# A change to a kernel

A Trainium2 kernel in raw Bass. Each change is traced through the code before it is run; then its result is given, and at the end why.

## The inputs

From the reference program:

~~~python
D_MODEL = 1024
BATCH = 1
SEQ = 512
DEPTH = 1
GRID_W = 64
CTX_LEN = 256
N_MIXERS = 4
D_FF = 4 * D_MODEL
N_MOD = 6
EPS = 1e-6
CONV_W = 3
HG_HEAD_DIM = 128
HG_HEADS = D_MODEL // HG_HEAD_DIM
HG_CHUNK = 32
S5_GROUP = 16
S5_GROUPS = D_MODEL // S5_GROUP
S5_STATE = 64
S5_DT_MIN = 1e-3
S5_DT_MAX = 1e-1
NA_HEADS = 16
NA_HEAD_DIM = D_MODEL // NA_HEADS
NA_ROWS = 8
NA_COLS = 16
NA_STRIP = 2 * NA_COLS
DEPTH_2 = 2
N_ATTN_HEADS = 8
HEAD_DIM = D_MODEL // 16
ATTN_DIM = N_ATTN_HEADS * HEAD_DIM
Q_BLOCK = 128
FORGET_BIAS_MEAN = 3.0
POOL_WINDOWS = (2, 4, 8, 16)
N_POOL_GROUPS = len(POOL_WINDOWS)
POOL_GROUP_DIM = D_MODEL // 8
POOL_DIM = N_POOL_GROUPS * POOL_GROUP_DIM
EVEN_IN_DIM = 3 * ATTN_DIM + N_ATTN_HEADS + POOL_DIM
EVEN_MIX_DIM = ATTN_DIM + POOL_DIM
CONV_DIM = D_MODEL
CONV_WIDTH = 31
D_FF_2 = 2816
FFN_CONV_WIDTH = 3
N_EVEN = (DEPTH_2 + 1) // 2
N_ODD = DEPTH_2 // 2
_drawn_inputs = setup_inputs
def setup_inputs(seed=0):
    out = dict(first_inputs(seed))
    for name, value in second_inputs(seed + 1).items():
        if name != "x":
            out[name + "_2"] = value
    return out
def setup_inputs(seed=0):
    import zlib
    import numpy as np
    out = dict(_drawn_inputs(seed))
    spreads = {}
    factors = {'norm_gains': 3.136,
     'even_q_norm_g_2': 6.268,
     'even_k_norm_g_2': 4.957,
     'odd_dw_b_2': 3.386,
     'odd_ln_b_2': 6.951,
     'ffn_conv_b_2': 3.341,
     'odd_norm_g_2': 3.405,
     'odd_ln_g_2': 3.218}
    for name, (base, spread) in spreads.items():
        noise = np.random.default_rng([zlib.crc32(name.encode()), seed]).standard_normal(out[name].shape)
        drawn = base * np.exp(spread * noise) if base else spread * noise
        out[name] = jnp.asarray(drawn.astype(out[name].dtype))
    for name, factor in factors.items():
        out[name] = (out[name] * factor).astype(out[name].dtype)
    return out
~~~

## The kernel

This version passes the check below. Parts that the changes do not touch are left out, as marked.

~~~python
from contextlib import ExitStack
import concourse.bass as bass
from concourse import mybir
F32 = mybir.dt.float32
F32R = mybir.dt.float32r
ALU = mybir.AluOpType
ACT = mybir.ActivationFunctionType
AX = mybir.AxisListType
ds = bass.ds
P = 128
T = 512
TB = T // P
D = 1024
DC = D // P
# ... lines 15 to 31 left out
UW = 256
# ... lines 33 to 35 left out
U_EVEN = U_MLP + 32
U_EOUT = U_EVEN + 8
U_PW1 = U_EOUT + 4 + 34
# ... lines 39 to 57 left out
S_EPS, S_BF, S_CS, S_MOD, S_DUMP = 0, 1, 2, 10, 58
# ... lines 59 to 66 left out
def halves(u, n):
    return u * 2 + (n - 2 * FIRST)
# ... lines 69 to 84 left out
def roots(stat, half=1):
# ... lines 86 to 97 left out
def program(nc, i, out):
    ctx = ExitStack()
    with ctx:
        base = (nc.sbuf_base + 63) // 64 * 64
        def at(name, kib, shape, dt=F32):
            return nc.alloc_sbuf_tensor_at(name, shape, dt, offset=base + int(kib * 1024))
        def sem(name):
            return ctx.enter_context(nc.semaphore(name))
# ... lines 106 to 113 left out
        WH_3 = at("WH_3", 64, [P, 8, UW], F32R)
        WL_3 = at("WL_3", 72, [P, 8, UW], F32R)
# ... lines 116 to 118 left out
        RAW = at("RAW", 80, [P, 2, 8, UW])
        WH = at("WH", 96, [P, 2, 8, UW], F32R)
        WL = at("WL", 112, [P, 2, 8, UW], F32R)
        Y = at("Y", 128, [P, DC, T])
        XROW = at("XROW", 128, [P, TB, D])
        ARAW_2 = at("ARAW_2", 156.5, [P, 2, 8, UW])
# ... lines 125 to 138 left out
        ARAW = at("ARAW", 172.5, [P, 2, 8, UW])
# ... lines 140 to 146 left out
        PRD = at("PRD", 64, [P, RING, T])
        SQS = at("SQS", 76, [P, T])
        WP = at("WP", 184.625, [P, 4, P])
# ... lines 150 to 155 stand in the diff
        PR = at("PR", 180.625, [P, 2, T])
        PT = at("PT", 188.625, [P, 2, T])
        TA = at("TA", 188.5, [P, 2, T])
# ... lines 159 to 178 left out
        def sc_(k, n=1):
            return small[:, k:k + n]
        s_raw = [sem("unit_loaded_even"), sem("unit_loaded_odd")]
        s_gate = [sem("gate_columns_loaded_even"), sem("gate_columns_loaded_odd")]
        s_hi, s_lo = sem("half_unit_hi"), sem("half_unit_lo")
        s_raw0 = [None] + [sem(f"first_pieces_loaded_{i}") for i in range(1, 4)]
        s_hi0, s_lo0 = sem("first_piece_hi"), sem("first_piece_lo")
        s_mm, s_ev = sem("unit_multiplied"), sem("unit_banks_emptied")
# ... lines 187 to 207 left out
        sp_g = sem("unscaled_split_hi")
        s_rt, s_rc, s_vr = sem("root_turned"), sem("root_columns"), sem("last_v_rows")
        s_pn, e_g = sem("postnorm_scaled"), sem("logit_scaled")
# ... lines 211 to 217 stand in the diff
        e_u, e_w = sem("pool_input"), sem("window_step")
        s_wp, e_mx, s_pm, e_ph = sem("pool_w"), sem("pool_mixed"), sem("pool_product"), sem("pool_hi")
        q_p, q_h, q_l = (sem("qk_" + x) for x in ("scaled", "hi", "lo"))
# ... lines 221 to 246 left out
        def first_unit(u, i):
            k = slice(2 * i, 2 * i + 2)
            if u < 2:
                return RAW[:, 1 - u, k, :], WH[:, 1 - u, k, :], WL[:, 1 - u, k, :]
            return RAW_3[:, k, :], WH_3[:, k, :], WL_3[:, k, :]
        def wview(name, layer=0):
            return i[name][layer].rearrange("(k p) n -> p k n", p=P)
        @block.sync
        def _(sp):
            def load(u, j, w, c0, k0=0, kn=8):
                if isinstance(u, int) and u < FIRST + 2:
                    sp.wait_ge(s_lo0, pieces(3, u - FIRST))
                else:
                    sp.wait_ge(s_lo, halves(u - 2, 2))
                sp.dma_start(RAW[:, j, 0:kn, :], w[:, k0:k0 + kn, ds(c0, UW)]).then_inc(s_raw[j], 16)
            def load_mod(a):
                if a == 9:
                    sp.wait_ge(s_ap, 3)
                else:
                    sp.wait_ge(s_ad, 3 if a == 8 else a - 5)
                sp.dma_start(ARAW[:, a % 2], ada[:, :, a * UW:a * UW + UW]).then_inc(s_ar[a % 2], 16)
            def load_first_mod(i, part):
                a = (4 + i, i)[part]
                if i >= 2:
                    sp.wait_ge((s_ad, s_ap)[part], i - 1)
                dst, done = ((ARAW, s_ar), (ARAW_2, s_ar2))[i % 2]
                sp.dma_start(dst[:, part], ada[:, :, a * UW:a * UW + UW]).then_inc(done[part], 16)
# ... lines 274 to 280 left out
            def rows(name, ap, n):
                t, r = ROWS[name]
                sp.dma_start(VROW[r:r + n, t, :], ap).then_inc(s_vin if t else s_vin0, 16)
# ... lines 284 to 291 left out
            for b in range(TB):
                sp.dma_start(XROW[:, b, :], i["x"][0, b * P:b * P + P, :]).then_inc(s_xin[b], 16)
# ... lines 294 to 319 left out
            sp.dma_start(small[0:8, S_BF:S_BF + 1], i["even_b_f_2"].rearrange("a h -> h a")).then_inc(s_vin2, 16)
# ... lines 321 to 334 left out
            for g in range(4):
                if g == 3:
                    sp.wait_ge(s_ad, 20)
                    sp.dma_start(FRAW[:, :, :], ein[:, :, 1536:1536 + P]).then_inc(s_fw, 16)
                    sp.dma_start(WP[:, :, :], i["even_w_pool_2"][0].rearrange("g c d -> c g d")).then_inc(s_wp, 16)
# ... lines 340 to 349 left out
            eout = wview("even_w_out_2")
            def load_head(h):
                slot, tile, rows = h % SLOTS, h // 2, slice(h % 2 * DH, h % 2 * DH + DH)
                part, place = slot // 2, slot % 2
                sp.wait_ge(q_l, (3, 4, 7, 8)[tile])
                if h == 0:
                    sp.wait_ge(e_c, 13)
                    sp.wait_ge(s_zero, 3)
                if h == 2:
                    sp.wait_ge(s_mm, U_EVEN + 8)
                if h >= SLOTS:
                    sp.wait_ge(a_s, 4 * (h - SLOTS) + 4)
                for dst, src in ((QHL[part][0:DH, place, :], QKH[rows, tile, :]),
# ... lines 363 to 369 left out
                    sp.dma_start(dst.bitcast(F32), src.bitcast(F32)).then_inc(s_hd[slot], 16)
                if 2 <= h < SLOTS:
                    for dst, src in ((QR[1][DH + 2:DH + 4, place, :], QR[0][DH + 2:DH + 4, place, :]),
                                     (KR[1][DH:DH + 2, place, :], KR[0][DH:DH + 2, place, :])):
                        sp.dma_start(dst.bitcast(F32), src.bitcast(F32)).then_inc(s_hd[slot], 16)
            load(U_EOUT, 0, eout, 0)
            load_head(0)
            load_head(1)
            load(U_EOUT + 1, 1, eout, UW)
            load_head(2)
            load_head(3)
            load_head(4)
            load_head(5)
            load(U_EOUT + 2, 0, eout, 2 * UW)
# ... lines 384 to 405 stand in the diff
            with sp.Fori(0, 2) as it:
                for j in range(2):
                    load(it * 2 + (U_PW2 + j), j, pw2, it * (2 * UW) + j * UW)
            feed_forward(1)
            rows_out = out[0].rearrange("(b p) d -> p b d", p=P)
            for n in range(3):
                sp.wait_ge(s_yc, 2 * n + 4)
                sp.dma_start(rows_out[:, :, n * UW:n * UW + UW], XROW[:, :, n * UW:n * UW + UW]).then_inc(s_out, 16)
            for b in range(TB):
                sp.wait_ge(s_ya, b + 1)
                sp.dma_start(out[0, b * P:b * P + P, 3 * UW:D], XROW[:, b, 3 * UW:D]).then_inc(s_out, 16)
            sp.wait_ge(s_out, 16 * (3 + TB))
        @block.gpsimd
        def _(pool):
            for m, v in ((IDENT, 0.0), (ONES, 1.0), (BD, 0.0), (MASK, 0.0)):
                pool.memset(m[:, :].bitcast(F32), v).then_inc(s_const0, 1)
            pool.memset(sc_(S_EPS), EPS).then_inc(s_const, 1)
# ... lines 423 to 436 left out
            pool.tensor_tensor(SHP[:, :, :], ARAW[:, 1, :, P:UW], sc_(S_CS, 8)[:, :, None].to_broadcast([P, 8, P]), ALU.mult
                               ).then_inc(s_sh, 1)
            for n, half in enumerate((4, 2, 1)):
# ... lines 440 to 454 left out
            pool.wait_ge(s_mm, U_MLP + 32)
# ... lines 456 to 478 left out
            def add_scaled(n):
                for k in range(1, TAPS_ADD[n]):
                    before = added_tap(n, k)
                    if n < DC - 2 and k == ADDS_AHEAD[n] + 1:
                        pool.wait_ge(s_lo, halves(U_PW1 + n + 3, 2))
# ... lines 484 to 512 left out
        def _(act):
            def hi_half(u, j, half, kn=8):
                if half == 0:
                    act.wait_ge(s_mm, u - 2 if isinstance(u, int) and u < FIRST + 2 else u - 1)
                    act.wait_ge(s_raw[j], u * 8 - (16, 8)[j])
                    if isinstance(u, int) and U_PW1 <= u < U_PW2:
                        act.wait_ge(s_gate[j], (u - U_PW1 - j) * 8 + 16)
                a, b = (0, 4) if half == 0 else (4, kn)
                act.activation(WH[:, j, a:b, :], RAW[:, j, a:b, :], ACT.Copy).then_inc(s_hi, 1)
# ... lines 522 to 532 left out
            def rms(stat, scale, bank=ST_BANK):
                act.wait_ge(s_ss, roots(stat))
                act.activation(R[:, :], PS_[:, bank, :], ACT.Ln, bias=sc_(S_EPS), scale=scale).then_inc(s_ln, 1)
                act.wait_ge(s_ln, roots(stat))
                act.activation(R[:, :], R[:, :], ACT.Exp, scale=-0.5).then_inc(s_r, 1)
            def split_shift(m, gs, sh, chunks=range(DC)):
                for c in chunks:
# ... lines 540 to 543 left out
                    act.activation(XH[:, c, :], TF[:, c % 2, :], ACT.Copy).then_inc(sp_h, 1)
            def first_hi(i, units=range(FIRST)):
                for u in units:
# ... lines 547 to 551 left out
                    act.activation(hi, raw, ACT.Copy).then_inc(s_hi0, 1)
            def root_of_rows():
# ... lines 554 to 561 left out
                act.activation(sc_(S_RR, TB), sc_(S_RS, TB), ACT.Ln, bias=sc_(S_EPS), scale=1.0 / D).then_inc(s_ln, 1)
# ... lines 563 to 566 left out
                for b in range(TB):
                    act.activation(TF[:, 1, b * P:b * P + P], IDENT[:, :].bitcast(F32), ACT.Copy, scale=sc_(S_RR + b)
# ... lines 569 to 574 left out
            def half_rms(half):
                n = roots(ST_X3, half)
                act.wait_ge(s_ss, n)
                act.activation(R[:, tokens(half)], PS_[:, HALF_BANKS[half], 0:TH], ACT.Ln, bias=sc_(S_EPS), scale=1.0 / D
                               ).then_inc(s_ln, 1)
                act.wait_ge(s_ln, n)
                act.activation(R[:, tokens(half)], R[:, tokens(half)], ACT.Exp, scale=-0.5).then_inc(s_r, 1)
            def split_half_pair(half, p):
                act.wait_ge(sp_t, 16 + 4 * half + p + 1)
# ... lines 584 to 589 stand in the diff
            act.wait_ge(s_ve, 1)
            act.activation(sc_(S_CS, 8), col("c", 0, 8), ACT.Silu).then_inc(s_cs, 1)
            act.preload_act_table_set(LN_EXP)
# ... lines 593 to 604 left out
            for u in range(12):
                v = split_in(u)
                if v is not None:
                    hi_half(v, v % 2, 0)
                step = u // 3
                if u % 3 == 1:
                    for c in range(2):
                        n = 2 * step + c
                        act.wait_ge(c_z, n + 1)
                        act.activation(TA[:, c, :], ZP[:, c, 1:T + 1], ACT.Copy, scale=col("sc_conv", 8 + n)
                                       ).then_inc(c_t, 1)
                if v is not None:
                    hi_half(v, v % 2, 1)
                if u == 2:
                    act.wait_ge(s_vt, 3)
                if u % 3 == 2:
                    for c in range(2):
                        n = 2 * step + c
                        act.wait_ge(c_g, n + 1)
                        act.activation(HH[:, n, :], TA[:, c, :], ACT.Copy).then_inc(c_h, 1)
# ... lines 625 to 667 left out
            act.wait_ge(s_fw, 16)
            act.activation(FH[:, :, :], FRAW[:, :, :], ACT.Copy).then_inc(s_fh, 1)
# ... lines 670 to 688 left out
            def tile_squares(m):
# ... lines 690 to 692 left out
                for n in (m, m + 1):
# ... lines 694 to 696 left out
                    act.activation(SQH[:, n % 2, :], SQT[:, QK_TILES[n], :], ACT.Copy).then_inc(e_hi, 1)
# ... lines 698 to 705 left out
            def scaled_hi(m):
                for n in (m, m + 1):
                    act.wait_ge(q_p, n + 1)
                    act.activation(QKH[:, QK_TILES[n], :], QK[:, QK_TILES[n], :], ACT.Copy).then_inc(q_h, 1)
            act.activation(BDR[:, :], BD[:, :], ACT.Copy).then_inc(e_bd, 1)
# ... lines 711 to 718 left out
            def turned_exponentials(k):
# ... lines 720 to 723 left out
                act.activation(PT[:, k % 2, 0:n], PS_[:, 4 + k % 2, 0:n], ACT.Copy).then_inc(a_tc, 1)
# ... lines 725 to 729 left out
            for s in range(4 * HEADS + 2):
                if s == 2:
                    act.wait_ge(s_rc, 1)
                    act.wait_ge(s_mm, U_EVEN + 8)
# ... lines 734 to 749 left out
            for c in range(4):
                act.wait_ge(a_ot, 4 * c + 4)
                act.activation(HH[:, c, :], PS_[:, 4 + c, :], ACT.Copy).then_inc(a_h, 1)
# ... lines 753 to 763 left out
            for u in range(U_EOUT, U_EOUT + 4):
                out_window(ST_F0, u, 2 * (u - U_EOUT), "ffn_norm", 0)
            rms(ST_F0, 1.0 / D)
            def turned_copy(nth, n):
                b = nth % 2 * 2
                act.wait_ge(s_yt, nth + 1)
                act.activation(XROW[:, b:b + 2, n * UW:n * UW + UW],
                               PS_[:, TURN_BANKS[nth % 4], :].rearrange("p (b n) -> p b n", b=2), ACT.Copy
                               ).then_inc(s_yc, 1)
            def feed_forward(layer, next_stat):
                u = U_FFN[layer]
                t0 = 4 * 11 * layer
                act.preload_act_table_set(SILU)
                for first, steps, kn in GROUPS:
                    with act.Fori(0, steps) as it:
                        for j, half in ((0, 0), (1, NG)):
                            hi_half(it * 2 + (u + 2 + j), j, 0)
                            for c in range(2):
# ... lines 782 to 785 left out
                                act.activation(TA[:, c, :], ZP[:, c, 2:T + 2], ACT.Identity,
                                               scale=col(f"fw{layer}2", it * 2 + (half + 2 * first + c)),
                                               bias=col(f"fb{layer}", it * 2 + (half + 2 * first + c))).then_inc(f_t, 1)
                            hi_half(it * 2 + (u + 2 + j), j, 1)
                            for c in range(2):
# ... lines 791 to 793 left out
                                else:
                                    act.wait_ge(f_p, it * 2 + (t0 // 2 + 2 * first + c + 1))
                                    act.activation(HH[:, ds(it * 2 + c, 1), :], TF[:, c:c + 1, :], ACT.Copy).then_inc(f_h, 1)
                    u += 2 * steps
                    last = first + steps == 11
                    if not last:
                        with act.Fori(0, 2) as it:
# ... lines 801 to 806 stand in the diff
                        else:
                            for half in range(2):
                                turned_copy(half, 3)
                        for v in range(u, u + (2 if next_stat is not None else 4)):
                            if v + 2 < U_END:
                                hi_half(v + 2, v % 2, 0)
                                hi_half(v + 2, v % 2, 1)
                            if next_stat is not None:
                                for c in range(2):
                                    n = 2 * (v - u) + c
# ... lines 817 to 826 stand in the diff
            split_half_pair(0, 1)
            square_half_pair(1)
            split_half_pair(0, 2)
# ... lines 830 to 838 stand in the diff
            def square_chunk(n):
                if n < 2:
                    act.wait_ge(g_z, n + 1)
# ... lines 842 to 848 left out
            def diagonals(n):
                if n >= 3:
                    act.wait_ge(g_m, n - 2)
                for k in range(TAPS_PE[n]):
                    act.activation(DG[:, n % 2, k, :], IDENT[:, :].bitcast(F32), ACT.Copy,
                                   scale=col("dw_w0", 8 * (TAPS - TAPS_PE[n] + k) + n)).then_inc(g_d, 1)
            for n in range(DC):
                j, single = n % 2, n == DC - 1
                if n == 2:
                    act.wait_ge(g_x, 1)
                    act.activation(C0H[:, :], CV[:, 0, :], ACT.Copy).then_inc(g_0, 1)
                act.wait_ge(s_mm, U_PW1 + n + 1)
                if n >= 2:
                    act.wait_ge(g_u, n - 1)
                act.activation(TF[:, j, :], PS_[:, 2 * j + 1, :], ACT.Sigmoid).then_inc(g_s, 1)
                if single:
# ... lines 865 to 872 stand in the diff
                    act.activation(PIVOT[:, :], PS_[:, TAP_BANKS[0][0], :], ACT.Copy).then_inc(g_c, 1)
                act.wait_ge(g_u, n + 1)
                for k in range(TAPS_ADD[n]):
# ... lines 876 to 878 left out
                    act.activation(PRD[:, before % RING, :] if k else CP[:, n, :], UPAD[:, n, tap:tap + T], ACT.Copy,
                                   scale=col("dw_w0", 8 * tap + n)).then_inc(g_p, 1)
                if single:
                    hi_half(U_PW1 + n + 2, j, 0)
                    hi_half(U_PW1 + n + 2, j, 1)
# ... lines 884 to 887 left out
                elif n == 5:
                    square_chunk(2)
                    square_chunk(3)
                elif n == 6:
# ... lines 892 to 897 left out
            act.activation(R[:, :], R[:, :], ACT.Ln, bias=sc_(S_EPS)).then_inc(n_l, 1)
# ... lines 899 to 901 left out
            for c in range(DC):
# ... lines 903 to 908 left out
                act.activation(HH[:, c, :], TF[:, c % 2, :], ACT.Copy).then_inc(n_h, 1)
# ... lines 910 to 918 left out
        def _(dve):
            tt, stt = dve.tensor_tensor, dve.scalar_tensor_tensor
            def lo_half(u, j, half, kn=8):
                dve.wait_ge(s_hi, halves(u, half + 1))
                a, b = (0, 4) if half == 0 else (4, kn)
                tt(WL[:, j, a:b, :], RAW[:, j, a:b, :], WH[:, j, a:b, :].bitcast(F32), ALU.subtract).then_inc(s_lo, 1)
# ... lines 925 to 952 left out
            def split(m, gs=None, gain=None, k=0):
# ... lines 954 to 958 left out
                for c in range(DC):
                    dve.wait_ge(sp_h, 8 * m + c + 1)
                    if gain is None:
                        tt(XL[:, c, :], TF[:, c % 2, :], XH[:, c, :].bitcast(F32), ALU.subtract).then_inc(s_x, 1)
                    else:
                        stt(XL[:, c, :], TA[:, c % 2, :], col(gain, k + c), XH[:, c, :].bitcast(F32), ALU.mult,
                            ALU.subtract).then_inc(s_x, 1)
# ... lines 966 to 969 left out
            def add_half_pair(half):
                if half == 0:
                    dve.wait_ge(h_mm, 2)
                else:
                    dve.wait_ge(s_mm, U_PW1)
                x = X[:, 6:8, tokens(half)]
                tt(x, PS_[:, 2 + half, :].rearrange("p (c t) -> p c t", c=2), x, ALU.add).then_inc(s_xu, 1)
                if half == 1:
                    dve.wait_ge(s_xu, 8 * ST_X3 + 8)
                    dve.tensor_copy(sc_(S_DUMP), sc_(S_EPS)).then_inc(s_ev, 1)
# ... lines 980 to 988 left out
            def lo_half_pair(half, p):
                for c in (2 * p, 2 * p + 1):
                    dve.wait_ge(sp_h, 16 + 8 * half + c + 1)
                    stt(XL[:, c, tokens(half)], TA[:, p % 2, in_pair(c)], col("odd_norm", c),
                        XH[:, c, tokens(half)].bitcast(F32), ALU.mult, ALU.subtract).then_inc((h_x, s_x)[half], 1)
# ... lines 994 to 1019 left out
            def residual_window(u, j, n, stat=None, dst=X, first=False, prep=True, gain=None, k=0):
                dve.wait_ge(s_mm, u + 1)
                for c in range(2):
# ... lines 1023 to 1027 left out
                    elif c == 1:
                        ins.then_inc(s_ev, 1)
                if stat is not None:
                    dve.wait_ge(s_xu, 8 * stat + n + 2)
                    dve.tensor_copy(sc_(S_DUMP), sc_(S_EPS)).then_inc(s_ev, 1)
# ... lines 1033 to 1222 left out
            for g in range(4):
                with dve.Fori(0, 2) as it:
                    for j in range(2):
# ... lines 1226 to 1230 left out
                        dve.tensor_copy(sc_(S_DUMP), sc_(S_EPS)).then_inc(s_ev, 1)
# ... lines 1232 to 1244 left out
            dve.wait_ge(s_fh, 1)
            tt(FL[:, :, :], FRAW[:, :, :], FH[:, :, :].bitcast(F32), ALU.subtract).then_inc(s_fl, 1)
# ... lines 1247 to 1253 left out
            dve.wait_ge(s_f, 1)
# ... lines 1255 to 1257 left out
            def log_decays():
                dve.wait_ge(e_a, 3)
                stt(TF[0:8, 1, :], CA[:, 1, 0:T], 0.0, CA[:, 0, 0:T], ALU.min, ALU.subtract).then_inc(e_c, 1)
# ... lines 1261 to 1275 left out
            def scaled_lo(m):
                for n in (m, m + 1):
                    t = QK_TILES[n]
                    dve.wait_ge(q_h, n + 1)
                    tt(QKL[:, t, :], QK[:, t, :], QKH[:, t, :].bitcast(F32), ALU.subtract).then_inc(q_l, 1)
            for p in range(8):
# ... lines 1282 to 1284 left out
                else:
                    dve.wait_ge(s_mm, u + 1)
                if p < 2:
# ... lines 1288 to 1291 left out
                    dve.tensor_copy(sc_(S_DUMP), sc_(S_EPS)).then_inc(s_ev, 1)
                    if p == 0:
                        log_decays()
                elif p < 6:
# ... lines 1296 to 1299 left out
                    dve.tensor_copy(sc_(S_DUMP), sc_(S_EPS)).then_inc(s_ev, 1)
                else:
# ... lines 1302 to 1309 left out
                    ins.then_inc(s_ev, 1)
# ... lines 1311 to 1327 left out
                if p == 2:
                    dve.wait_ge(s_f, 1)
# ... lines 1330 to 1334 left out
                    tt(CRB[:, 1, :], CA[:, 1, 256:256 + T], CRB[:, 0, :].bitcast(F32), ALU.subtract).then_inc(e_c, 1)
# ... lines 1336 to 1342 left out
            for s in range(4 * HEADS + 4):
# ... lines 1344 to 1358 left out
                if s % 4 == 0 and 12 <= s < 28:
                    g = s // 4 - 3
                    dve.wait_ge(e_ph, g + 1)
                    stt(HLP[:, POOL_TILES[g], :], PS_[:, POOL_BANK, :], col("pool_scale", g),
                        HHP[:, POOL_TILES[g], :].bitcast(F32), ALU.mult, ALU.subtract).then_inc(s_x, 1)
            for c in range(4):
                dve.wait_ge(a_h, c + 1)
                tt(HL[:, c, :], PS_[:, 4 + c, :], HH[:, c, :].bitcast(F32), ALU.subtract).then_inc(s_x, 1)
# ... lines 1367 to 1369 left out
            def feed_forward(layer, next_stat):
# ... lines 1371 to 1373 left out
                dve.wait_ge(s_r, roots((ST_F0, ST_F1)[layer]))
                for first, steps, kn in GROUPS:
                    with dve.Fori(0, steps) as it:
                        for j, half in ((0, 0), (1, NG)):
                            dve.wait_ge(s_mm, it * 2 + (u + 1 + j))
# ... lines 1379 to 1383 left out
                            lo_half(it * 2 + (u + 2 + j), j, 0)
                            dve.wait_ge(f_z, z + 2)
                            dve.tensor_copy(sc_(S_DUMP), sc_(S_EPS)).then_inc(s_ev, 1)
                            for tap in (1, 0):
                                for c in range(2):
# ... lines 1389 to 1393 left out
                                    stt(TA[:, c, :], ZP[:, c, tap:tap + T],
                                        col(f"fw{layer}{tap}", it * 2 + (half + 2 * first + c)), TA[:, c, :],
# ... lines 1396 to 1401 left out
                            lo_half(it * 2 + (u + 2 + j), j, 1)
                            if j == 1:
                                for c in range(2):
                                    n = it * 2 + c
                                    dve.wait_ge(f_h, it * 2 + (t0 // 2 + 2 * first + c + 1))
                                    tt(HL[:, ds(n, 1), :], TF[:, c:c + 1, :], HH[:, ds(n, 1), :].bitcast(F32),
                                       ALU.subtract).then_inc(s_h, 1)
                    u += 2 * steps
                    if first + steps < 11:
# ... lines 1411 to 1416 stand in the diff
                        for v in range(u, u + (2 if next_stat is not None else 3)):
                            residual_window(v, v % 2, 2 * (v - u), next_stat, prep=v + 2 < U_END)
# ... lines 1419 to 1427 stand in the diff
            add_half_pair(1)
            lo_half_pair(0, 1)
            scale_half_pair(0, 2)
# ... lines 1431 to 1435 left out
            lo_half_pair(1, 0)
            scale_half_pair(1, 2)
            lo_half_pair(1, 1)
# ... lines 1439 to 1446 stand in the diff
                dve.wait_ge(s_mm, U_PW1 + n + 1)
                dve.wait_ge(g_s, n + 1)
# ... lines 1449 to 1455 stand in the diff
                done, single = sum(TAPS_DVE[:n]), n == DC - 1
                a, b = (PS_[:, bank, :] for bank in TAP_BANKS[n % 2])
                for tap in range(TAPS_DVE[n]):
# ... lines 1459 to 1471 left out
                    elif tap >= 2:
# ... lines 1473 to 1486 left out
            lo_half(U_PW2 + 1, 1, 0)
            lo_half(U_PW2 + 1, 1, 1)
            dve.wait_ge(n_s, DC - POOL_SUMS - 1)
            dve.wait_ge(n_d, 1)
            stt(R[:, :], PS_[:, SQUARE_BANK, :], 1.0 / D, TF[:, 0, :], ALU.mult, ALU.subtract).then_inc(n_v, 1)
# ... lines 1492 to 1504 left out
            for c in range(DC):
# ... lines 1506 to 1508 left out
                tt(HL[:, c, :], TF[:, c % 2, :], HH[:, c, :].bitcast(F32), ALU.subtract).then_inc(s_x, 1)
# ... lines 1510 to 1516 left out
            for b in range(TB):
                dve.wait_ge(s_yr, b + 1)
                tt(XROW[:, b, 3 * UW:D], PS_[:, LAST_BANKS[b], 0:UW], XROW[:, b, 3 * UW:D], ALU.add).then_inc(s_ya, 1)
        @block.tensor
        def _(pe):
            def product(u, j, mh, ml, kn=8, ready=None, base_=0, stat=None):
                pe.wait_ge(s_ev, u - 1)
                for k in range(kn):
                    if k == 0 or k == 4:
                        pe.wait_ge(s_lo, halves(u, k // 4 + 1))
# ... lines 1527 to 1529 left out
                    for c in range(2):
                        wh, wl = (w[:, j, k, c * P:c * P + P] for w in (WH, WL))
# ... lines 1532 to 1535 left out
                mm.then_inc(s_mm, 1)
            def first_chunk(u, units, mh, ml, base_, s_hi_chunk, hi):
                pe.wait_ge(s_hi_chunk, hi)
                for j in units:
                    pe.wait_ge(s_lo, halves(u + j, 1))
                    for c in range(2):
                        wh, wl = (w[:, j, 0, c * P:c * P + P] for w in (WH, WL))
# ... lines 1543 to 1548 left out
            def two_units(u, mh, ml, base_, s_hi_chunk, hi):
                pe.wait_ge(s_ev, u)
                first_chunk(u, (0, 1), mh, ml, base_, s_hi_chunk, hi)
                for first, last, units in ((1, 5, (0, 1)), (5, 8, (0,)), (5, 8, (1,))):
                    for k in range(first, last):
                        pe.wait_ge(s_x, base_ + k + 1)
                        for j in units:
                            if k == 4:
                                pe.wait_ge(s_lo, halves(u + j, 2))
                            for c in range(2):
                                wh, wl = (w[:, j, k, c * P:c * P + P] for w in (WH, WL))
# ... lines 1560 to 1563 left out
                    if last == 8:
                        mm.then_inc(s_mm, 1)
# ... lines 1566 to 1626 left out
            def first_product(u, k):
                raw, hi, lo = first_unit(u, k // 2)
                mm = None
                for c in range(2):
                    wh, wl = (w[:, k % 2, c * P:c * P + P] for w in (hi, lo))
# ... lines 1632 to 1757 left out
            for k in range(8):
# ... lines 1759 to 1765 left out
                else:
# ... lines 1767 to 1774 left out
                    for c in range(2):
                        wh, wl = (w[:, 0, k, c * P:c * P + P] for w in (WH, WL))
# ... lines 1777 to 1839 left out
            def out_part(u, n, c):
# ... lines 1841 to 1845 left out
                wh, wl = (w[:, j, 4 + n, c * P:c * P + P] for w in (WH, WL))
# ... lines 1847 to 1886 left out
            def out_chunk(u, n):
# ... lines 1888 to 1892 left out
                if n == 0:
                    pe.wait_ge(s_lo, halves(u, 2))
                    if u >= U_EOUT + 2:
                        pe.wait_ge(s_ev, u - 1)
                pe.wait_ge(s_x, 24 + n + 1)
                for c in range(2):
                    wh, wl = (w[:, j, k, c * P:c * P + P] for w in (WH, WL))
# ... lines 1900 to 1903 left out
                if n == 7:
                    mm.then_inc(s_mm, 1)
# ... lines 1906 to 1919 left out
            def first_two(u, base_, kn):
                for k0, k1, j in ((0, 4, 0), (0, 4, 1), (4, kn, 0), (4, kn, 1)):
                    if k0 == 0:
                        pe.wait_ge(s_ev, u + j - 1)
                    pe.wait_ge(s_lo, halves(u + j, k0 // 4 + 1))
                    for k in range(k0, k1):
                        pe.wait_ge(s_h, base_ + k + 1)
                        for c in range(2):
                            wh, wl = (w[:, j, k, c * P:c * P + P] for w in (WH, WL))
# ... lines 1929 to 1932 left out
                    if k1 == kn:
                        mm.then_inc(s_mm, 1)
# ... lines 1935 to 1957 left out
            def half_product(u, half, base_, kn, parts=(0, 1)):
                j = u % 2
                if half == 0:
                    pe.wait_ge(s_ev, u - 1)
                for c in parts:
                    for k in range(kn):
                        if half == 0 and c == 0:
                            if k in (0, 4):
                                pe.wait_ge(s_lo, halves(u, k // 4 + 1))
                            pe.wait_ge(s_h, base_ + k + 1)
                        wh, wl = (w[:, j, k, c * P:c * P + P] for w in (WH, WL))
# ... lines 1969 to 1972 left out
                    if c == 1:
                        mm.then_inc(s_mm if half else h_mm, 1)
# ... lines 1975 to 1989 left out
            def last_columns(u, base_, kn):
                pe.wait_ge(s_ev, u - 6)
                turned(0, 3)
                first_two(u, base_, kn)
                pe.wait_ge(s_ev, u + 1)
                turned(2, 0)
                product(u + 2, u % 2, HH, HL, kn, s_h, base_)
                pe.wait_ge(s_ev, u + 2)
# ... lines 1998 to 2000 left out
                pe.wait_ge(s_lo, halves(u + 3, 2))
                for b in range(TB):
                    if b == 2:
                        pe.wait_ge(s_ev, u + 3)
# ... lines 2005 to 2032 left out
            def taps(n):
# ... lines 2034 to 2048 left out
                mm.then_inc(g_m, 1)
                if n == DC - 1:
                    pe.wait_ge(s_ev, U_PW2 - 1)
                    keep_busy(1, 0)
# ... lines 2053 to 2065 stand in the diff
                            mm = pe.matmul(o, wl, XH[:, k, tokens(half)], start=False, stop=(k == 7))
                        if half == 0 and k == 1:
                            half_sum(1)
                mm.then_inc(s_mm, 1)
            def unit_with_taps(n):
# ... lines 2071 to 2077 stand in the diff
                        pe.matmul(PS_[:, TAP_BANKS[0][0], :], MASK[:, :], C0H[:, :], start=True, stop=True).then_inc(g_n, 1)
                    if k == 4 and n >= 2:
# ... lines 2080 to 2086 stand in the diff
                        mm = pe.matmul(o, wl, XH[:, k, :], start=False, stop=(k == 7))
                mm.then_inc(s_mm, 1)
            first_unit_by_halves()
            pe.wait_ge(g_k, 1)
# ... lines 2091 to 2099 left out
_INS = ["x", "c", "ada_w", "ada_b", "norm_gains", "mlp_w_in", "mlp_w_out", "sc_w_in", "sc_conv", "sc_w_out",
        "even_norm_g_2", "even_w_in_2", "even_b_f_2", "even_q_norm_g_2", "even_k_norm_g_2", "even_w_pool_2",
        "even_pool_scale_2", "even_w_out_2", "odd_norm_g_2", "odd_w_pw1_2", "odd_dw_w_2", "odd_dw_b_2",
        "odd_ln_g_2", "odd_ln_b_2", "odd_w_pw2_2", "ffn_norm_g_2", "ffn_w_up_2", "ffn_conv_w_2",
# ... lines 2104 to 2118 left out
~~~

## The check

Each version is built for the chip and then run in the instruction-level simulator with its race detector on. The run must end, and the outputs must be finite and agree with the reference within bounds. A version can fail by a data race, a semaphore race, a deadlock, NaN or inf, wrong values, a read of memory that it has not written, or a refusal by the build. The simulator fills memory that was never written with NaN and refuses most reads of bytes that still belong to an earlier tile. The race detector takes semaphore waits and drains, with what follows from them, as order. Queue order serves between TensorE's matmuls and transposes, except in the row-tile case below; on another engine it does not order a compute instruction's write after an earlier compute instruction's read, whatever the distance. It also counts as data races, when nothing orders them, two engines on one PSUM bank and 32-partition quadrant, reads included; two matmuls from different row tiles of one tiling mode into one bank and quadrant; and two Pool instructions in which different Q7 cores both read or both write the same 16 partitions, the cores being counted from each operand's start partition. A wait on an engine's compute instruction covers its earlier compute instructions. Most reads of SBUF or PSUM bytes last written under another tensor's name are refused, padding included.

## Change 1, to the kernel above

~~~diff
--- before.py
+++ after.py
@@ -150,6 +150,9 @@
         QKH = at("QKH", 148.5, [P, 8, T], F32R)
         QKL = at("QKL", 128, [P, 8, T], F32R)
         QHL = [at("QHL_0", 172.625, [P, 2, T], F32R), at("QHL_1", 24, [P, 2, T], F32R)]
+        RAWX = at("RAWX", 172.625, [P, 8, UW])
+        WHX = [at("WHX_0", 128, [P, 8, UW], F32R), at("WHX_1", 148.5, [P, 8, UW], F32R)]
+        WLX = [at("WLX_0", 136, [P, 8, UW], F32R), at("WLX_1", 156.5, [P, 8, UW], F32R)]
         KHH = [at("KHH_0", 176.625, [P, 2, T], F32R), at("KHH_1", 28, [P, 2, T], F32R)]
         QR = [at("QR_0", 48, [DH + 4, 2, T], F32R), at("QR_1", 32, [DH + 4, 2, T], F32R)]
         KR = [at("KR_0", 52, [DH + 4, 2, T], F32R), at("KR_1", 36, [DH + 4, 2, T], F32R)]
@@ -211,7 +214,7 @@
         c_z, c_t, c_y, c_g, c_h = (sem("gconv_" + x) for x in ("cv", "centre", "taps", "gated", "hi"))
         m_r, m_f, m_h = (sem("mlp_" + x) for x in ("relu", "squared", "hi"))
         f_z, f_t, f_y, f_s, f_p, f_h = (sem("ffn_" + x) for x in ("z", "centre", "taps", "silu", "product", "hi"))
-        s_fw, s_fh, s_fl, s_f = sem("forget_w"), sem("forget_w_hi"), sem("forget_w_lo"), sem("forget_logits")
+        s_fw, s_fh, s_fl, s_f = sem("ahead_w"), sem("ahead_w_hi"), sem("ahead_w_lo"), sem("forget_logits")
         e_f, e_a, e_c = sem("logit_biased"), sem("logit_act"), sem("cumsum_step")
         e_q, e_sq, s_hn, e_ln, e_r = (sem("qk_" + x) for x in ("chunk", "squared", "head_sum", "ln", "rms"))
         e_hi, e_lo, e_bd = sem("qk_square_hi"), sem("qk_square_lo"), sem("head_ones_rounded")
@@ -384,22 +387,33 @@
             load_head(6)
             load(U_EOUT + 3, 1, eout, 3 * UW)
             load_head(7)
+            pw1, pw2 = wview("odd_w_pw1_2"), wview("odd_w_pw2_2")
+            pw1 = pw1.rearrange("p k (h n) -> p k h n", h=2)
+            def first_conf_unit(n):
+                if n == 0:
+                    sp.wait_ge(s_mm, U_EOUT + 4)
+                else:
+                    sp.wait_ge(s_fl, 3)
+                for h in range(2):
+                    sp.dma_start(RAWX[:, :, h * P:h * P + P], pw1[:, :, h, n * P:n * P + P]).then_inc(s_fw, 16)
             def feed_forward(layer):
                 up, down = wview("ffn_w_up_2", layer), wview("ffn_w_down_2", layer)
                 u = U_FFN[layer]
+                if layer == 0:
+                    first_conf_unit(0)
                 for first, steps, kn in GROUPS:
                     with sp.Fori(0, steps) as it:
                         load(it * 2 + u, 0, up, it * UW + first * UW)
                         load(it * 2 + (u + 1), 1, up, it * UW + (F2 + first * UW))
+                    if layer == 0 and first == 4:
+                        first_conf_unit(1)
                     u += 2 * steps
                     with sp.Fori(0, 2) as it:
                         for j in range(2):
                             load(it * 2 + (u + j), j, down, it * (2 * UW) + j * UW, 2 * first, kn)
                     u += 4
             feed_forward(0)
-            pw1, pw2 = wview("odd_w_pw1_2"), wview("odd_w_pw2_2")
-            pw1 = pw1.rearrange("p k (h n) -> p k h n", h=2)
-            for n in range(DC):
+            for n in range(2, DC):
                 sp.wait_ge(s_lo, halves(U_PW1 + n - 2, 2))
                 sp.dma_start(RAW[:, n % 2, :, 0:P], pw1[:, :, 0, n * P:n * P + P]).then_inc(s_raw[n % 2], 16)
                 sp.dma_start(RAW[:, n % 2, :, P:UW], pw1[:, :, 1, n * P:n * P + P]).then_inc(s_gate[n % 2], 16)
@@ -584,6 +598,13 @@
                 for c in (2 * p, 2 * p + 1):
                     act.activation(XH[:, c, tokens(half)], TA[:, p % 2, in_pair(c)], ACT.Copy, scale=col("odd_norm", c)
                                    ).then_inc(sp_h, 1)
+            def early_hi(n, half):
+                u, j = U_PW1 + n, n % 2
+                act.wait_ge(s_mm, u - 3)
+                act.wait_ge(s_raw[j], u * 8 - (16, 8)[j])
+                act.wait_ge(s_gate[j], (n - j) * 8 + 16)
+                a, b = (0, 4) if half == 0 else (4, 8)
+                act.activation(WH[:, j, a:b, :], RAW[:, j, a:b, :], ACT.Copy).then_inc(s_hi, 1)
             def split_unscaled(stat, c, gain, k):
                 act.wait_ge(s_xu, 8 * stat + c + 1)
                 act.activation(XH[:, c, :], X[:, c, :], ACT.Copy, scale=col(gain, k + c)).then_inc(sp_g, 1)
@@ -801,6 +822,11 @@
                             for j in range(2):
                                 hi_half(it * 2 + (u + 2 + j), j, 0)
                                 hi_half(it * 2 + (u + 2 + j), j, 1)
+                        if layer == 0:
+                            n = first // 4
+                            act.wait_ge(s_fw, 48 + 32 * n)
+                            for k in (slice(0, 4), slice(4, 8)):
+                                act.activation(WHX[n][:, k, :], RAWX[:, k, :], ACT.Copy).then_inc(s_fh, 1)
                     else:
                         if next_stat is not None:
                             act.preload_act_table_set(LN_EXP)
@@ -817,10 +843,8 @@
                                     square(next_stat, n, X[:, n, :])
                     u += 4
             feed_forward(0, ST_X3)
-            hi_half(U_PW1, 0, 0)
             square(ST_X3, 4, X[:, 4, :])
             square(ST_X3, 5, X[:, 5, :])
-            hi_half(U_PW1, 0, 1)
             square_half_pair(0)
             half_rms(0)
             split_half_pair(0, 0)
@@ -830,9 +854,9 @@
             half_rms(1)
             split_half_pair(0, 3)
             split_half_pair(1, 0)
-            hi_half(U_PW1 + 1, 1, 0)
+            early_hi(2, 0)
             split_half_pair(1, 1)
-            hi_half(U_PW1 + 1, 1, 1)
+            early_hi(2, 1)
             split_half_pair(1, 2)
             split_half_pair(1, 3)
             act.preload_act_table_set(SIGMOID)
@@ -865,8 +889,12 @@
                     diagonals(n)
                     square_chunk(5)
                 else:
-                    hi_half(U_PW1 + n + 2, j, 0)
-                    hi_half(U_PW1 + n + 2, j, 1)
+                    if n == 0:
+                        early_hi(3, 0)
+                        early_hi(3, 1)
+                    elif n >= 2:
+                        hi_half(U_PW1 + n + 2, j, 0)
+                        hi_half(U_PW1 + n + 2, j, 1)
                     diagonals(n)
                 if n == 2:
                     act.wait_ge(g_n, 1)
@@ -1411,6 +1439,12 @@
                         with dve.Fori(0, 2) as it:
                             for j in range(2):
                                 residual_window(it * 2 + (u + j), j, it * 4 + 2 * j)
+                        if layer == 0:
+                            n = first // 4
+                            for half, k in enumerate((slice(0, 4), slice(4, 8))):
+                                dve.wait_ge(s_fh, 2 * n + half + 2)
+                                tt(WLX[n][:, k, :], RAWX[:, k, :], WHX[n][:, k, :].bitcast(F32), ALU.subtract
+                                   ).then_inc(s_fl, 1)
                     else:
                         if next_stat is not None:
                             clear_sum(next_stat)
@@ -1419,9 +1453,19 @@
                     u += 4
             feed_forward(0, ST_X3)
             residual_window(U_PW1 - 2, 0, 4, ST_X3, prep=False)
-            lo_half(U_PW1, 0, 0)
+            dve.wait_ge(s_lo, halves(U_PW1, 0))
+            dve.tensor_copy(sc_(S_DUMP), sc_(S_EPS)).then_inc(s_raw[0], 16)
+            dve.wait_ge(s_raw[0], U_PW1 * 8 - 16)
+            dve.tensor_copy(sc_(S_DUMP), sc_(S_EPS)).then_inc(s_raw[1], 16)
+            dve.wait_ge(s_raw[1], U_PW1 * 8)
+            dve.tensor_copy(sc_(S_DUMP), sc_(S_EPS)).then_inc(s_gate[0], 16)
+            dve.wait_ge(s_gate[0], 16)
+            dve.tensor_copy(sc_(S_DUMP), sc_(S_EPS)).then_inc(s_gate[1], 16)
+            dve.wait_ge(s_gate[1], 16)
+            dve.tensor_copy(sc_(S_DUMP), sc_(S_EPS)).then_inc(s_hi, 4)
+            dve.wait_ge(s_hi, halves(U_PW1 + 1, 2))
+            dve.tensor_copy(sc_(S_DUMP), sc_(S_EPS)).then_inc(s_lo, 4)
             add_half_pair(0)
-            lo_half(U_PW1, 0, 1)
             scale_half_pair(0, 0)
             scale_half_pair(0, 1)
             lo_half_pair(0, 0)
@@ -1439,8 +1483,9 @@
             scale_half_pair(1, 3)
             lo_half_pair(1, 2)
             lo_half_pair(1, 3)
-            lo_half(U_PW1 + 1, 1, 0)
-            lo_half(U_PW1 + 1, 1, 1)
+            lo_half(U_PW1 + 2, 0, 0)
+            lo_half(U_PW1 + 2, 0, 1)
+            dve.wait_ge(s_mm, U_PW1 + 1)
             dve.memset(UPAD[:, :, 0:PADU], 0.0).then_inc(s_zero, 1)
             def pw1_window(n):
                 j = n % 2
@@ -1449,7 +1494,10 @@
                 tt(UPAD[:, n, PADU:], PS_[:, 2 * j, :], TF[:, j, :], ALU.mult).then_inc(g_u, 1)
                 dve.wait_ge(g_u, n + 1)
                 dve.tensor_copy(sc_(S_DUMP), sc_(S_EPS)).then_inc(s_ev, 1)
-                if n < DC - 1:
+                if n == 0:
+                    lo_half(U_PW1 + 3, 1, 0)
+                    lo_half(U_PW1 + 3, 1, 1)
+                elif 2 <= n < DC - 1:
                     lo_half(U_PW1 + n + 2, j, 0)
                     lo_half(U_PW1 + n + 2, j, 1)
             def taps(n):
@@ -2053,13 +2101,12 @@
             def first_unit_by_halves():
                 for half in range(2):
                     for k in range(8):
-                        if half == 0 and k in (0, 4):
-                            if k == 0:
-                                pe.wait_ge(s_ev, U_PW1 - 1)
-                            pe.wait_ge(s_lo, halves(U_PW1, k // 4 + 1))
+                        if half == 0 and k == 0:
+                            pe.wait_ge(s_ev, U_PW1 - 1)
+                            pe.wait_ge(s_fl, 3)
                         pe.wait_ge(*((h_x, k + 1), (s_x, 40 + k + 1))[half])
                         for c in range(2):
-                            wh, wl = (w[:, 0, k, c * P:c * P + P] for w in (WH, WL))
+                            wh, wl = (w[:, k, c * P:c * P + P] for w in (WHX[0], WLX[0]))
                             o = PS_[:, c, tokens(half)]
                             pe.matmul(o, wh, XH[:, k, tokens(half)], start=(k == 0), stop=False)
                             pe.matmul(o, wh, XL[:, k, tokens(half)], start=False, stop=False)
@@ -2071,7 +2118,9 @@
                 u, j = U_PW1 + n, n % 2
                 pe.wait_ge(s_ev, u - 1)
                 for k in range(8):
-                    if k == 0 or k == 4:
+                    if n == 1 and k == 0:
+                        pe.wait_ge(s_fl, 5)
+                    if n > 1 and k % 4 == 0:
                         pe.wait_ge(s_lo, halves(u, k // 4 + 1))
                     if k == 2 and n == 3:
                         pe.wait_ge(g_0, 1)
@@ -2080,7 +2129,7 @@
                         taps(n - 1)
                     pe.wait_ge(s_x, 40 + k + 1)
                     for c in range(2):
-                        wh, wl = (w[:, j, k, c * P:c * P + P] for w in (WH, WL))
+                        wh, wl = (w[:, k, c * P:c * P + P] for w in ((WHX[1], WLX[1]) if n == 1 else (WH[:, j], WL[:, j])))
                         o = PS_[:, 2 * j + c, :]
                         pe.matmul(o, wh, XH[:, k, :], start=(k == 0), stop=False)
                         pe.matmul(o, wh, XL[:, k, :], start=False, stop=False)
~~~

### Trace

1. Hunks in order.
   - Layout: RAWX 172.625–180.625, WHX 128–136 and 148.5–156.5, WLX 136–144 and 156.5–164.5 KiB.
   - `s_fw`/`s_fh`/`s_fl` get new string names.
   - SP: `first_conf_unit(0/1)` is added to FFN 0, and the pw1 load loop starts at 2.
   - ACT: `early_hi` is defined; WHX splits follow down groups 0 and 4; hi splits of units U, U+1 (U = U_PW1) are removed and those of U+2, U+3 come earlier.
   - DVE: WLX splits; a chain of dummy increments on `s_raw`, `s_gate`, `s_hi`, `s_lo`; lo splits moved; a wait before the UPAD memset.
   - PE: units U and U+1 read WHX/WLX and wait on `s_fl`.

2. Numbers. `s_raw0` has three entries after None and `first_unit` uses u = 0, 1, 2 style slots, so FIRST reads as 3 or 4; only the offset 2·FIRST depends on it. With FIRST = 3, `halves(u, n)` = 2u+n-6. The offset cancels in the comparisons below. U is even, since its slot is 0.

3. Do the skipped units leave the counts right? After unit U-1, `s_lo` and `s_hi` are 2U-6, and `halves(U, 0)` is 2U-6. `s_raw[0]` is 8(U-2)-16 = 8U-32; +16 gives 8U-16, the awaited value. `s_raw[1]` is 8(U-1)-8 = 8U-16; +16 gives 8U, awaited. The gates go 0 to 16. `s_hi` +4 is 2U-2 = `halves(U_PW1 + 1, 2)`. `s_lo` +4 is 2U-2. Every count agrees.

4. Can a different increment meet one of these waits? The SP load n=2 waits `s_lo` ≥ 2U-4, reached only by the final +4, which follows the waits on all other sums. Its DMAs then make `s_raw[0]` 8U and `s_gate[0]` 32. `early_hi(2)` asks for 8(U+2)-16 = 8U and 2·8+16 = 32. Load n=3 waits 2U-2; `early_hi(3)` asks 8(U+3)-8 = 8U+16 on `s_raw[1]` and 32 on `s_gate[1]`, both met. ACT raises `s_hi` only after those loads, so its increments follow the DVE's +4. Earlier DMAs on `s_raw` had landed, because the DVE's own lo splits waited on ACT's hi splits, which waited on them. No semaphore race appears.

5. Are increments of 4 and 16 on a VectorE `tensor_copy` legal? The Trainium skill gives 16 as the DMA rule and 1 for compute semaphores in its constraint list; it states no refusal by the builder. This stays a small doubt. The writes to S_DUMP are each followed by a wait on their own increment.

6. Slot reuse. `early_hi(2)` writes WH[:, 0], last read by unit U-2, and waits `s_mm` ≥ U-1, which means U-2 finished. `early_hi(3)` writes WH[:, 1], last read by U-1, and waits `s_mm` ≥ U. WL writes follow through `s_hi`. RAW slots were last read by the lo splits of U-2 and U-1, both before the dummy `s_lo` increment. These are closed.

7. Later units. Window 0 makes lo of U+3, window 1 none, windows 2 to 6 make U+4 to U+8. ACT's else branch has the same pairing: n=0 gives U+3, n=1 none, n≥2 gives U+n+2. SP n=4 waits `halves(U_PW1 + 2, 2)`, satisfied by the lo splits placed before the memset. Pool's wait for unit U+n+3 at n=0 meets U+3 from window 0, at n=1 U+4 from window 2, as before. No unit is missed or doubled.

8. Early loads. `s_fw` is 16 from FRAW, then 48 and 80; ACT waits 48+32n. `s_fh` is 1, then 3, then 5; DVE waits 2, 3 and 4, 5. `s_fl` goes 1, 3, 5; SP waits 3 before refilling RAWX, and PE waits 3 for unit U and 5 for U+1. The refill follows DVE's reads, and ACT's through `s_fh`. Two DMAs share `s_fw`, but only their full sum is awaited, as the Trainium skill's DMA page requires. All bytes of RAWX are written: 2×128 columns for 8 chunks.

9. Does SP deadlock at `sp.wait_ge(s_mm, U_EOUT + 4)`? Unit U_EOUT+3 needs its own load, already issued, its lo halves, and `s_ev` ≥ U_EOUT+2. Its hi split belongs two units before, in the window of U_EOUT+1. The split of U_EOUT+4, whose load is now held back, belongs to the window of U_EOUT+2, which ACT and DVE reach after what unit U_EOUT+3 needs. The cost is time, not a cycle, as far as the printed lines show.

10. Does SP deadlock at `s_fl` ≥ 3 in group 4? The DVE reaches it after group 0's down windows. The last hi splits there use the first two up units of group 4, issued already. ACT then waits `s_fw` ≥ 48, issued before FFN 0. For n=1, ACT waits 80, whose load precedes group 4's down loads. ACT's hi splits inside group 4's down loop need down loads issued right after it and the first two up loads of the next group, issued after those. No cycle.

11. Who held the new bytes? RAWX lies over QHL_0 and KHH_0, which the attention products read; `s_mm` ≥ U_EOUT+4 covers earlier PE work. It ends at 180.625, where PR begins. WHX/WLX lie over QKL and QKH, whose head copies had landed before those products. ACT writes WHX[0] after FFN group 0. XROW is written again only at FFN 1.

12. What comes after? The added `dve.wait_ge(s_mm, U_PW1 + 1)` puts the UPAD memset after unit U. Could a conv buffer lie over WHX[1], read until `s_mm` = U+2? ACT writes `CP[:, 0, :]` during unit U+1, after only `g_u` ≥ 1. The offsets of UPAD, CP, CV and DG are in left-out lines, so this cannot be settled. UPAD holding 8·(512+30) words is 16.94 KiB; starting at 128 it would end below 148.5.

13. Operands. `WH[:, j]` then `w[:, k, ...]` gives the same [P, 128] slices; WHX is F32R, written by ACT as the other halves are. Unit U keeps `s_ev` ≥ U-1, and U+1 keeps `s_ev` ≥ U. The removed hi splits carried waits `s_mm` ≥ U-1 and U; the neighbouring half splits have their own `sp_t` waits, and the DVE's second add keeps `s_mm` ≥ U.

14. Forecast: the printed counts agree everywhere and no cycle forms. The riskiest access is unit U+1's read of WHX[1], ordered after its writers by `pe.wait_ge(s_fl, 5)`; what may overwrite it rests on unseen offsets, a possible data race. A pass is the likelier result.

Verdict before the run: it passes the check (chance of passing: 70 in 100).

### Result

The version passed the check. It also gave the right result on a Trainium2 chip.

## Why change 1 passed

A near version failed with a data race:

~~~text
RaceCondition: Single-core race (core 0)
WRITE(small_125) without proper synchronization with prior op WRITE(small_125) which is DVE instruction #1116, but this WRITE is only synchronized with DVE instructions through #1114.
Prior Instruction I-6619 : DVE TensorCopy out=[dt.float32@small_125_set+58:[[136, 128], [1, 1]]] in=[dt.float32@small_125_set:[[136, 128], [1, 1]]]  update:S[unit_loaded_even]+=16
Current Instruction I-6621 : DVE TensorCopy out=[dt.float32@small_125_set+58:[[136, 128], [1, 1]]] in=[dt.float32@small_125_set:[[136, 128], [1, 1]]]  update:S[unit_loaded_odd]+=16
~~~

From that version to this one:

~~~diff
--- before.py
+++ after.py
@@ -1454,7 +1454,16 @@
             feed_forward(0, ST_X3)
             residual_window(U_PW1 - 2, 0, 4, ST_X3, prep=False)
-            for sems in ((s_raw[0], 16), (s_raw[1], 16), (s_gate[0], 16), (s_gate[1], 16), (s_hi, 4), (s_lo, 4)):
-                dve.wait_ge(s_lo, halves(U_PW1, 0))
-                dve.tensor_copy(sc_(S_DUMP), sc_(S_EPS)).then_inc(*sems)
+            dve.wait_ge(s_lo, halves(U_PW1, 0))
+            dve.tensor_copy(sc_(S_DUMP), sc_(S_EPS)).then_inc(s_raw[0], 16)
+            dve.wait_ge(s_raw[0], U_PW1 * 8 - 16)
+            dve.tensor_copy(sc_(S_DUMP), sc_(S_EPS)).then_inc(s_raw[1], 16)
+            dve.wait_ge(s_raw[1], U_PW1 * 8)
+            dve.tensor_copy(sc_(S_DUMP), sc_(S_EPS)).then_inc(s_gate[0], 16)
+            dve.wait_ge(s_gate[0], 16)
+            dve.tensor_copy(sc_(S_DUMP), sc_(S_EPS)).then_inc(s_gate[1], 16)
+            dve.wait_ge(s_gate[1], 16)
+            dve.tensor_copy(sc_(S_DUMP), sc_(S_EPS)).then_inc(s_hi, 4)
+            dve.wait_ge(s_hi, halves(U_PW1 + 1, 2))
+            dve.tensor_copy(sc_(S_DUMP), sc_(S_EPS)).then_inc(s_lo, 4)
             add_half_pair(0)
             scale_half_pair(0, 0)
~~~

The change skips the RAW/WH/WL slots for two units and repays their counts with six DVE copies, all writing the same word, `sc_(S_DUMP)`. Their counts must add up, and the six writes must be ordered.

In the near version each copy was preceded only by `dve.wait_ge(s_lo, halves(U_PW1, 0))`, which no copy before the last raises. The message names the consequence: I-6621 (`unit_loaded_odd`) writes `small_125` column 58 after I-6619 (`unit_loaded_even`), DVE #1116, while synchronized only through #1114. The rule comes from the check: DVE queue order does not order these writes, but a wait does.

Here `dve.wait_ge(s_raw[0], U_PW1 * 8 - 16)` needs I-6619's counterpart to have completed, because 8U-32+16 = 8U-16 (U = U_PW1). The waits for 8U on `s_raw[1]`, 16 on each gate and `halves(U_PW1 + 1, 2)` on `s_hi` order the next four pairs. The sixth copy raises `s_lo` last, so the held loads start only after the other five sums are complete.

The new buffers are ordered too: PE waits for `s_fl` at 3 and 5, SP refills RAWX after 3, and `dve.wait_ge(s_mm, U_PW1 + 1)` holds the UPAD memset until unit U has been read.

The trace in hindsight. The forecast was right. The recounted sums of steps 3 and 4, 8U-16, 8U, 16, 16, 2U-2 and 2U-2, hold. Step 5 is false in "The writes to S_DUMP are each followed by a wait on their own increment": five of six are; the last, raising `s_lo`, is not, and later `s_xu` waits cover it before `add_half_pair(1)` writes there. Step 5 also gave those waits no reason, though they close the near version's race. The result settles its doubt about increments of 4 and 16: the build accepts them. It also settles, for the check, step 12's doubt over WHX[1], which rested on left-out offsets. Step 9 leaned on left-out split placement.

To carry over. When dummy DVE copies repay semaphore counts for skipped work, check both the sums and that each copy to the shared dump word is ordered after its predecessor, by a drain or by a wait from which the predecessor's completion follows, such as a wait for an increment that only its predecessor or a later DVE compute instruction can complete; a repeated wait on an older value orders nothing between them.
